# A change to a kernel

A Trainium2 kernel in raw Bass for eight cores. Each change is traced through the code before it is run; then its result is given, and at the end why.

## The inputs

From the reference program:

~~~python
D_MODEL = 1024
BATCH = 8
SEQ = 2048
DEPTH = 2
GRID_W = 64
CTX_LEN = 256
EPS = 1e-6
A_HEADS = 4
A_HEAD_DIM = 64
A_WIDTH = 2 * A_HEADS * A_HEAD_DIM
ROPE_THETA = 10000.0
ATTN_Q_BLOCK = 128
B_HEADS = 4
B_KEY_DIM = 128
B_VAL_DIM = 128
B_KEY_TOT = B_HEADS * B_KEY_DIM
B_WIDTH = B_HEADS * B_VAL_DIM
HGRN_CHUNK = 64
C_GROUPS = 4
C_GROUP_DIM = 128
C_WIDTH = C_GROUPS * C_GROUP_DIM
C_CHUNK = 128
D_WIDTH = 512
CONV_W = 3
EVEN_SPLITS = (A_WIDTH, A_WIDTH, A_WIDTH, A_WIDTH, B_KEY_TOT, B_WIDTH, B_KEY_TOT, B_KEY_TOT, B_WIDTH)
ODD_SPLITS = (C_WIDTH, C_WIDTH, C_WIDTH, D_WIDTH, D_WIDTH, D_WIDTH, D_WIDTH)
EVEN_IN = sum(EVEN_SPLITS)
ODD_IN = sum(ODD_SPLITS)
N_EVEN = (DEPTH + 1) // 2
N_ODD = DEPTH // 2
def setup_inputs(seed: int = 0) -> dict:
    key = jax.random.key(seed)
    ks = jax.random.split(key, 20)
    nrm = lambda k, shape, s: jax.random.normal(k, shape, jnp.float32) * s
    return {
        "x": nrm(ks[0], (BATCH, SEQ, D_MODEL), 1.0),
        "c": nrm(ks[1], (BATCH, D_MODEL), 1.0),
        "ctx": nrm(ks[2], (BATCH, CTX_LEN, D_MODEL), 1.0),
        "c_ctx": nrm(ks[3], (D_MODEL,), 1.0),
        "norm_gain": 1.0 + nrm(ks[4], (DEPTH, D_MODEL), 0.02),
        "ada_w": nrm(ks[5], (DEPTH, D_MODEL, 3 * D_MODEL), D_MODEL ** -0.5),
        "ada_b": nrm(ks[6], (DEPTH, 3 * D_MODEL), 0.02),
        "even_w_in": nrm(ks[7], (N_EVEN, D_MODEL, EVEN_IN), D_MODEL ** -0.5),
        "even_w_out": nrm(ks[8], (N_EVEN, A_WIDTH + B_WIDTH, D_MODEL), (A_WIDTH + B_WIDTH) ** -0.5),
        "attn_qk_gain": 1.0 + nrm(ks[9], (N_EVEN, 2, A_HEAD_DIM), 0.02),
        "attn_lambda": nrm(ks[10], (N_EVEN, 4, A_HEAD_DIM), 0.1),
        "attn_subln_gain": 1.0 + nrm(ks[11], (N_EVEN, 2 * A_HEAD_DIM), 0.02),
        "hgrn_lb_logits": nrm(ks[12], (2, N_EVEN + 1, B_KEY_TOT), 0.5),
        "hgrn_norm_gain": 1.0 + nrm(ks[13], (N_EVEN, B_VAL_DIM), 0.02),
        "odd_w_in": nrm(ks[14], (N_ODD, D_MODEL, ODD_IN), D_MODEL ** -0.5),
        "odd_w_out": nrm(ks[15], (N_ODD, C_WIDTH + D_WIDTH, D_MODEL), (C_WIDTH + D_WIDTH) ** -0.5),
        "gmlp_v_gain": 1.0 + nrm(ks[16], (N_ODD, C_WIDTH), 0.02),
        "gmlp_w_s": nrm(ks[17], (N_ODD, C_GROUPS, C_CHUNK, C_CHUNK), C_CHUNK ** -0.5),
        "gmlp_b_s": 1.0 + nrm(ks[18], (N_ODD, C_GROUPS, C_CHUNK), 0.02),
        "conv_w": nrm(ks[19], (N_ODD, CONV_W, D_WIDTH), CONV_W ** -0.5),
    }
~~~

## The kernel

This version passes the check below. Parts that the changes do not touch are left out, as marked.

~~~python
import numpy as np
import concourse.bass as bass
import concourse.mybir as mybir
from concourse.bass_utils import run_bass_kernel_spmd
from concourse.alu_op_type import AluOpType as ALU
F32 = mybir.dt.float32
BF16 = mybir.dt.bfloat16
AF = mybir.ActivationFunctionType
AX = mybir.AxisListType
D = 1024
SEQ = 2048
CTX = 256
NT = SEQ + CTX
EPS = 1e-6
LAM_INIT = 0.8 - 0.6 * 1.0
ENGINES = ("pe", "act", "dve", "pool", "sp")
class Waits:
# ... lines 18 to 20 left out
    def wait_ge(self, sem, value):
        if value > self.reached.get(sem.name, 0):
            self.reached[sem.name] = value
            self.engine.wait_ge(sem, value)
    def at(self, instruction, sem, value):
        if value > self.reached.get(sem.name, 0):
            self.reached[sem.name] = value
            instruction._wait_ge(sem, value)
        return instruction
class Use:
    def __init__(self, bank, full, before, after):
        self.bank = bank
        self.full = full
        self.before = before
        self.after = after
# ... lines 36 to 38 left out
        self.through = [0] * 8
        self.turn = 0
    def take(self, bank, readers=1):
        before = self.through[bank]
# ... lines 43 to 46 left out
        bank = banks[self.turn % len(banks)]
# ... lines 48 to 52 left out
        self.top = 0
# ... lines 54 to 62 left out
    def f32(self, *shape):
        n = int(np.prod(shape))
        off = self.top
        self.top += n
        assert self.top <= self.n, ("arena overflow", self.top, self.n)
        return self.view(self.ap[:, off:off + n], shape)
    def bf16(self, *shape):
        n = int(np.prod(shape))
        nw = (n + 1) // 2
        off = self.top
        self.top += nw
        assert self.top <= self.n, ("arena overflow", self.top, self.n)
        return self.view(self.ap[:, off:off + nw].bitcast(BF16)[:, 0:n], shape)
# ... lines 76 to 84 left out
ADA_FIRST = (2, 3, 0, 1)
ADA_LATER = ((0, 4), (0, 5), (1, 0), (1, 1), (1, 2), (1, 3), (1, 4), (1, 5))
def load_ada(k, out, l, n, sem):
    k.pool.dma_start(out=out, in_=k.adaw_d[l].rearrange("(k p) n -> p k n", p=128)[:, :, n * 512:(n + 1) * 512]).then_inc(sem, 16)
# ... lines 89 to 95 stand in the diff
            sp.dma_start(out=k.cs, in_=k.cs_d).then_inc(s["adab"], 16)
def pool_ada(k):
    pool, s = k.pool, k.s
    for i, n in enumerate(ADA_FIRST):
        load_ada(k, k.wada[i], 0, n, s["wada%d" % i])
    for g in (1, 2, 0, 3):
        pool.dma_start(out=k.wA[g], in_=k.ewA_d.rearrange("(k p) n -> p k n", p=128)[:, :, g * 512:(g + 1) * 512]).then_inc(s["wA%d" % g], 16)
    pool.memset(k.mh, -0.5)
    pool.memset(k.vaug[:, :, :, 128:130], 1.0)
def act_ada(k):
# ... lines 106 to 122 stand in the diff
    w.wait_ge(s["adab"], 32)
    for p in range(2):
        for half in range(2):
            to, of = slice(32 * half, 32 * half + 32), slice(64 * p + 32 * (1 - half), 64 * p + 32 * (1 - half) + 32)
            g_to = k.gqk[:, 64 * p + 32 * half:64 * p + 32 * half + 32].unsqueeze(1).to_broadcast([128, 16, 32])
            g_of = k.gqk[:, of].unsqueeze(1).to_broadcast([128, 16, 32])
            dve.tensor_tensor(out=k.tabC[:, :, p, to], in0=k.cs[:, :, 0:32], in1=g_to, op=ALU.mult)
            dve.scalar_tensor_tensor(out=k.tabS[:, :, p, to], in0=k.cs[:, :, 32:64], scalar=1.0 if half else -1.0, in1=g_of, op0=ALU.mult, op1=ALU.mult).then_inc(s["tab"], 1)
    dve.tensor_scalar(out=k.gS, in0=k.gS, scalar1=1.0 - LAM_INIT, scalar2=None, op0=ALU.mult)
    dve.tensor_tensor(out=k.lamb[:, 0:64], in0=k.lamb[:, 0:64], in1=k.lamb[:, 64:128], op=ALU.mult)
    dve.tensor_tensor(out=k.lamb[:, 128:192], in0=k.lamb[:, 128:192], in1=k.lamb[:, 192:256], op=ALU.mult).then_inc(s["lam"], 1)
# ... lines 134 to 164 stand in the diff
def with_q(t):
    return max(0, t - 1)
def qss_before(t):
    return 2 * t + max(0, t - 2)
def act_square_x(k, t):
    act, w, s = k.act, k.w["act"], k.s
    w.wait_ge(s["nsq"], t)
    sq = act.activation(out=k.junk, in_=k.xt[t % 3], func=AF.Square, accum_out=k.ssx[:, t:t + 1])
    w.at(sq, s["xt%d" % (t % 3)], 16 * (t // 3 + 1))
    sq.then_inc(s["nsq"], 1)
def sp_proj(k):
    sp, w, s = k.sp, k.w["sp"], k.s
# ... lines 177 to 187 stand in the diff
            w.wait_ge(s["hT"], t)
            w.wait_ge(s["xb"], t + 1)
            for c in range(8):
                mm = pe.transpose(out=pt[:, c, :], in_=k.xb[t % 2][:, c * 128:(c + 1) * 128], identity=k.identB)
            mm.then_inc(s["tr"], 1)
        if 0 <= step - 1 < N_TOK:
            t = step - 1
            lhs = k.hT[:, :, t * 128:(t + 1) * 128]
            b = 2 * (t % 2)
            w.wait_ge(s["hT"], t + 1)
            w.wait_ge(s["qk_read"], t - 1)
# ... lines 199 to 207 left out
            w.wait_ge(s["v_out"], t)
            for c in range(8):
                mm = pe.matmul(k.bank(4), lhsT=lhs[:, c, :], rhs=k.wA[2][:, c, :], start=(c == 0), stop=(c == 7))
            mm.then_inc(s["v"], 1)
            if t >= 2:
                w.wait_ge(s["wA3"], 16)
                w.wait_ge(s["g_out"], t - 2)
# ... lines 215 to 231 stand in the diff
            ev.then_inc(s["hT"], 1)
        if step + 2 < N_TOK:
            act_square_x(k, step + 2)
        if 0 <= step - 1 < N_TOK:
            t = step - 1
            b, lo = 2 * (t % 2), 0 if t >= 2 else 512
            w.wait_ge(s["qss"], qss_before(t - 1) + 1 if t else 0)
            sq = act.activation(out=k.sq[:, lo:1024], in_=k.psum[:, b:b + 2, :].rearrange("p b n -> p (b n)")[:, lo:1024], func=AF.Square)
            w.at(sq, s["qk"], t + 1)
            sq.then_inc(s["sqk"], 1)
            ev = act.copy(out=k.vaug[:, t, :, 0:128], in_=k.bank(4).rearrange("p (h n) -> p h n", n=128))
            w.at(ev, s["v"], t + 1)
            ev.then_inc(s["v_out"], 1)
            if t >= 2:
# ... lines 246 to 261 stand in the diff
            w.wait_ge(s["qk_read"], t + 1)
            w.wait_ge(s["rope_add"], with_q(t))
            w.wait_ge(s["qss"], qss_before(t + 1))
            w.wait_ge(s["qktr"], t - 1)
            f = dve.tensor_tensor(out=k.qkb[t % 2][:, 64 * lo:1024].rearrange("p (g n) -> p g n", n=64), in0=k.qc[t % 2][:, 64 * lo:1024].rearrange("p (g n) -> p g n", n=64),
# ... lines 267 to 305 stand in the diff
        if 0 <= step + 1 < N_TOK:
            t = step + 1
            r = 1 if t < 2 else 0
            w.wait_ge(s["tr"], t - 1)
            w.wait_ge(s["nmod"], t + 1)
            pool.tensor_tensor(out=k.xb[t % 2], in0=k.xt[t % 3], in1=k.bc[r][:, 0:D], op=ALU.add).then_inc(s["xb"], 1)
        if step + 2 < N_TOK:
            t = step + 2
            w.wait_ge(s["nsq"], t + 1)
            pool.tensor_scalar(out=k.ssx[:, t:t + 1], in0=k.ssx[:, t:t + 1], scalar1=1.0 / D, scalar2=EPS, op0=ALU.mult, op1=ALU.add).then_inc(s["nrs"], 1)
            w.wait_ge(s["nrs"], 2 * t + 1)
            pool.tensor_tensor(out=k.rsx[:, t:t + 1], in0=k.ssx[:, t:t + 1], in1=k.mh[:, 0:1], op=ALU.pow).then_inc(s["nrs"], 1)
# ... lines 318 to 329 stand in the diff
def acc_bank(m, t):
    return (m * 4 + t) // 3
def acc_of(k, m, t):
    c = ((m * 4 + t) % 3) * 130
    return k.psum[:, acc_bank(m, t), c:c + 130]
# ... lines 335 to 338 left out
def sp_attn(k):
    sp, w, s = k.sp, k.w["sp"], k.s
    w.wait_ge(s["qkT"], N_TOK)
    sp.dma_start(out=k.grow2[0:1, :], in_=k.ng_d[1:2, :]).then_inc(s["grow2"], 16)
    for n, (l, c) in enumerate(ADA_LATER):
        w.wait_ge(s["row2"], later_rows(n - 1))
        sp.dma_start(out=k.bias2[n % 2][0:1, :], in_=k.adab_d[l:l + 1, c * 512:(c + 1) * 512]).then_inc(s["bias%d" % (n % 2)], 16)
        if n >= 1:
            w.wait_ge(s["row2"], later_rows(n))
            sp.dma_start(out=k.mods_d[0:1, (n - 1) * 512:n * 512], in_=k.row2[(n - 1) % 2][0:1, :]).then_inc(s["mods%d" % ((n - 1) % 2)], 16)
    w.wait_ge(s["row2"], later_rows(8))
    sp.dma_start(out=k.mods_d[0:1, 7 * 512:8 * 512], in_=k.row2[1][0:1, :]).then_inc(s["mods1"], 16)
    for p in range(2):
        w.wait_ge(s["mods%d" % p], 64)
    sp.dma_start(out=k.gate_bc[0], in_=k.mods_d[0, 0:D].partition_broadcast(128)).then_inc(s["gate_bc"], 16)
# ... lines 354 to 359 stand in the diff
        mm = pe.matmul(k.bank(3 + 2 * (g % 2) + m), lhsT=k.qkT[rows, 4 + b // 4, j * 128:(j + 1) * 128], rhs=k.qkT[rows, b // 4, q0:q0 + 512], start=True, stop=True)
        w.at(mm, s["exp"], g - 1)
    mm.then_inc(s["score"], 1)
def pe_yt(k, b):
    pe, w, s = k.pe, k.w["pe"], k.s
    pyt = k.bank_bf(7)[:, 0:512].rearrange("p (t c) -> p t c", c=128)
    n = later_chunk(b + 1)
    if n is not None:
        w.wait_ge(s["row2"], later_rows(n + 1))
    w.wait_ge(s["yT"], b)
    w.wait_ge(s["ep_y"], 5 * (b + 1))
    for t in range(4):
        mm = pe.transpose(out=pyt[:, t, :], in_=k.ep_y[:, (b % 2) * 4 + t, :], identity=k.identB)
# ... lines 373 to 385 stand in the diff
                first = (m * 4 + t) % 3 == 0
                if j == 0 and b > 0 and (m, t) == (1, 2):
                    pe_score(k, g + 3)
                mm = pe.matmul(acc_of(k, m, t)[:, 0:129], lhsT=k.Et[g % 3][:, m * 512 + t * 128:m * 512 + (t + 1) * 128], rhs=k.vaug[:, j, b // 4, 0:129],
                               start=(j == 0 and first), stop=(j == N_KEYS - 1), skip_group_check=True)
                if j == 0 and first and b > 0:
                    w.at(mm, s["acc"], 3 * (b - 1) + acc_bank(m, t) + 1)
        mm.then_inc(s["pv"], 1)
        n = later_chunk(b)
        if n is not None and j < 8:
# ... lines 396 to 399 left out
            if j == 7:
                mm.then_inc(s["ada_mm"], 1)
        if b > 0 and j == 13:
            pe_yt(k, b - 1)
def act_attn(k):
    act, w, s = k.act, k.w["act"], k.s
    w.wait_ge(s["lam"], 2)
    act.activation(out=k.lamt[:, 2:4], in_=k.lamt[:, 0:2], func=AF.Exp).then_inc(s["lam_exp"], 1)
    for g in range(N_UNITS):
        w.wait_ge(s["pv"], g - 2)
# ... lines 410 to 415 stand in the diff
    dve.scalar_tensor_tensor(out=k.lamt[:, 4:5], in0=k.lamt[:, 3:4], scalar=-LAM_INIT, in1=k.lamt[:, 2:3], op0=ALU.add, op1=ALU.subtract).then_inc(s["lam"], 1)
    for b in range(N_BLOCKS):
        h, i = divmod(b, 4)
        acc = k.accS.rearrange("p (a c) -> p a c", c=130)
        w.wait_ge(s["pv"], N_KEYS * (b + 1))
        for bank, n in ((0, 390), (1, 390), (2, 260)):
# ... lines 422 to 424 left out
        dve.reciprocal(out=es[:, 0:8].unsqueeze(2), in_=acc[:, :, 128:129]).then_inc(s["ep"], 1)
# ... lines 426 to 433 left out
        for t in range(4):
            sl = (b % 2) * 4 + t
            w.wait_ge(s["ep"], 19 * b + 3 + t)
            dve.scalar_tensor_tensor(out=k.ep_f[:, 2 * sl + 1, :], in0=acc[:, t, 0:128], scalar=es[:, t:t + 1], in1=k.ep_f[:, 2 * sl, :], op0=ALU.mult, op1=ALU.add).then_inc(s["ep"], 1)
# ... lines 438 to 443 left out
        dve.tensor_scalar(out=es[:, 8:12], in0=es[:, 8:12], scalar1=1.0 / 128, scalar2=EPS, op0=ALU.mult, op1=ALU.add).then_inc(s["ep"], 1)
# ... lines 445 to 447 left out
            dve.scalar_tensor_tensor(out=k.ep_f[:, 2 * sl, :], in0=k.ep_f[:, 2 * sl + 1, :], scalar=es[:, 12 + t:13 + t], in1=k.gS, op0=ALU.mult, op1=ALU.mult).then_inc(s["ep"], 1)
        n = later_chunk(b + 1)
        if n is not None:
# ... lines 451 to 457 stand in the diff
                w.wait_ge(s["grow2"], 16)
                w.wait_ge(s["row2"], later_rows(n) + 1)
                add = dve.scalar_tensor_tensor(out=row, in0=row, scalar=1.0, in1=k.grow2[0:1, (c - 2) * 512:(c - 1) * 512], op0=ALU.add, op1=ALU.mult)
            add.then_inc(s["row2"], 1)
        w.wait_ge(s["ytr"], b + 1)
        dve.tensor_copy(out=k.yT[:, h, i * 512:(i + 1) * 512], in_=k.bank_bf(7)[:, 0:512]).then_inc(s["yT"], 1)
def pool_attn(k):
    pool, w, s = k.pool, k.w["pool"], k.s
    w.wait_ge(s["qkT"], N_TOK)
    for n in range(2):
        load_ada(k, k.wa2[n], ADA_LATER[n][0], ADA_LATER[n][1], s["wa2%d" % n])
    load_wvg(k)
# ... lines 470 to 476 stand in the diff
        pool.tensor_tensor(out=es[:, 12:16], in0=es[:, 8:12], in1=k.mh[:, 0:4], op=ALU.pow).then_inc(s["ep_y"], 1)
        w.wait_ge(s["ytr"], b - 1)
        for t in range(4):
# ... lines 480 to 543 left out
class HgrnUses:
# ... lines 545 to 548 left out
    def step(self, what, a, i):
# ... lines 550 to 578 left out
def sp_hgrn_consts(k):
    sp, w, s = k.sp, k.w["sp"], k.s
    w.wait_ge(s["score"], 8 * N_KEYS)
    for d in range(2):
        for e in range(2):
            sp.dma_start(out=k.lbl[:, d, e, :], in_=k.lbl_d[d, e].rearrange("(h p) -> p h", p=128), allow_slow_non_contiguous=True).then_inc(s["lbl"], 16)
    sp.dma_start(out=k.tri, in_=k.tri_d).then_inc(s["bconst"], 16)
    sp.dma_start(out=k.smask, in_=k.smask_d).then_inc(s["bconst"], 16)
    sp.dma_start(out=k.hgT, in_=k.hg_d.rearrange("(p o) -> p o", o=1), allow_slow_non_contiguous=True).then_inc(s["bconst"], 16)
def pe_hgrn(k):
# ... lines 589 to 592 left out
    for what, a, i in hgrn_order():
# ... lines 594 to 651 left out
        elif what == "U":
# ... lines 653 to 659 left out
            for d in range(2):
                c0 = block_tokens(pair_blocks(p)[d])[0] // 64
                for n, c in enumerate(group_chunks(i, d)):
                    half = c % 2
                    rows = slice(64 * half, 64 * half + 64)
# ... lines 665 to 693 left out
def act_hgrn(k):
# ... lines 695 to 699 left out
    for what, a, i in hgrn_order():
# ... lines 701 to 703 left out
        if what == "v":
            u = of["v", 0, i]
            w.wait_ge(s["full%d" % u.bank], u.full)
            act.copy(out=k.vtok[:, i, :], in_=k.bank(u.bank)).then_inc(s["free%d" % u.bank], 1)
# ... lines 708 to 711 left out
        elif what == "T":
# ... lines 713 to 719 left out
            act.copy(out=kt[:, :, 0:nt // 128, :], in_=pk[:, :, 0:nt // 128, :]).then_inc(s["free%d" % u.bank], 1)
# ... lines 721 to 745 left out
        elif what == "E":
            w.wait_ge(s["marg"], a + 1)
            for d in range(2):
                b = pair_blocks(p)[d]
                c0 = block_tokens(b)[0] // 64
                lo, hi = (0, nt // 64) if p else ((1, 4) if d == 0 else (0, 3))
# ... lines 752 to 754 left out
                act.activation(out=k.m[d][:, c0 + lo:c0 + hi], in_=k.marg[par][:, d, lo:hi], func=AF.Exp).then_inc(s["m"], 1)
# ... lines 756 to 762 left out
        elif what == "q":
            for d in range(2):
# ... lines 765 to 768 left out
                act.copy(out=k.qf[:, (b - 1) * 512:b * 512], in_=k.bank(u.bank)).then_inc(s["free%d" % u.bank], 1)
# ... lines 770 to 782 left out
def dve_hgrn(k):
# ... lines 784 to 790 left out
    dve.tensor_scalar(out=k.lbv[:, 0, :, :], in0=k.lbv[:, 0, :, :], scalar1=1.0, scalar2=None, op0=ALU.add).then_inc(s["lb_add"], 1)
# ... lines 792 to 795 left out
    dve.tensor_scalar(out=k.lbv[:, 2, :, :], in0=k.lbv[:, 0, :, :], scalar1=-1.0, scalar2=None, op0=ALU.add).then_inc(s["lbv"], 1)
    w.wait_ge(s["lbv"], 1)
    for what, a, i in hgrn_order():
# ... lines 799 to 803 left out
        if what == "mid":
# ... lines 805 to 816 left out
            dve.tensor_tensor(out=k.lall[:, 0:nch].unsqueeze(2), in0=G3[1][:, :, 63:64], in1=lfb[:, :, 63:64], op=ALU.add).then_inc(s["mid1"], 1)
            w.wait_ge(s["mid1"], a + 1)
            lo = 0 if p else 1
            dve.tensor_tensor(out=marg[:, 0, lo:nch].unsqueeze(2), in0=G3[0][:, lo:nch, 31:32], in1=k.lstb[0][:, cf + lo - 1:cf + nch - 1].unsqueeze(2), op=ALU.add)
            dve.tensor_tensor(out=k.lall[:, 8:8 + nch].unsqueeze(2), in0=k.lall[:, 0:nch].unsqueeze(2), in1=G3[1][:, :, 31:32], op=ALU.subtract).then_inc(s["mid2"], 1)
# ... lines 822 to 958 left out
def sp_wo0(k):
    sp, w, s = k.sp, k.w["sp"], k.s
# ... lines 961 to 964 left out
        sp.dma_start(out=k.o_stg[c % 3], in_=k.ewout_d[c * 128:(c + 1) * 128, :]).then_inc(s["wos%d" % (c % 3)], 16)
def sp_tail(k):
    sp, w, s = k.sp, k.w["sp"], k.s
# ... lines 968 to 973 left out
        sp.dma_start(out=k.o_xt[t], in_=k.x_d[t * 128:(t + 1) * 128, :]).then_inc(s["oxt%d" % t], 16)
    sp.dma_start(out=k.gate_bc[1], in_=k.mods_d[0, 3 * D:4 * D].partition_broadcast(128)).then_inc(s["gate_bc"], 16)
    sp.dma_start(out=k.bc1, in_=k.mods_d[0, D:3 * D].partition_broadcast(128)).then_inc(s["bc1"], 16)
    sp.dma_start(out=k.wsF, in_=k.ws_d.rearrange("g t s -> t g s")).then_inc(s["cconst"], 16)
    sp.dma_start(out=k.bsT, in_=k.bs_d.rearrange("g t -> t g"), allow_slow_non_contiguous=True).then_inc(s["cconst"], 16)
    sp.dma_start(out=k.vgS, in_=k.vg_d.partition_broadcast(128)).then_inc(s["cconst"], 16)
    for t in range(3):
        sp.dma_start(out=k.cwT[:, :, t], in_=k.cw_d[t].rearrange("(j p) -> p j", p=128), allow_slow_non_contiguous=True).then_inc(s["cw"], 16)
    for t in range(N_TILES):
        for u in us.o[t]:
            w.wait_ge(s["free%d" % u.bank], u.after)
        if t + 2 < N_TILES:
            sp.dma_start(out=k.o_xt[t % 2], in_=k.x_d[(t + 2) * 128:(t + 3) * 128, :]).then_inc(s["oxt%d" % (t % 2)], 16)
        sp.dma_start(out=k.out_d[t * 128:(t + 1) * 128, :], in_=k.xnew[t % 3]).then_inc(s["xst%d" % (t % 3)], 16)
    for c in range(8):
# ... lines 989 to 992 left out
        sp.dma_start(out=k.o_stg[c % 3], in_=k.owout_d[c * 128:(c + 1) * 128, :]).then_inc(s["wos%d" % (c % 3)], 16)
# ... lines 994 to 996 left out
    for i in range(4):
        sp.dma_start(out=k.xr[i], in_=k.out_d[i * 128:(i + 1) * 128, :]).then_inc(s["xr%d" % i], 16)
    for i in range(N_TILES):
        for u in uc.out[i]:
            w.wait_ge(s["free%d" % u.bank], u.after)
        sp.dma_start(out=k.out_d[i * 128:(i + 1) * 128, :], in_=k.xr[i % 4]).then_inc(s["store%d" % (i % 4)], 16)
        if i >= 1 and i + 3 < N_TILES:
            w.wait_ge(s["store%d" % ((i - 1) % 4)], 16 * ((i - 1) // 4 + 1))
            sp.dma_start(out=k.xr[(i - 1) % 4], in_=k.out_d[(i + 3) * 128:(i + 4) * 128, :]).then_inc(s["xr%d" % ((i - 1) % 4)], 16)
    for p in range(4):
        w.wait_ge(s["store%d" % p], 64)
def pe_tail(k):
# ... lines 1009 to 1011 left out
    for t in range(N_TILES + 3):
# ... lines 1013 to 1055 left out
        if 0 <= t - 1 < N_TILES:
            i, u = t - 1, us.t[t - 1]
            pt = k.bank_bf(u.bank).rearrange("p (j c) -> p j c", c=128)
# ... lines 1059 to 1063 left out
def act_tail(k):
# ... lines 1065 to 1067 left out
    for t in range(N_TILES + 3):
        if 0 <= t - 2 < N_TILES:
            i, u = t - 2, us.t[t - 2]
            pt = k.bank_bf(u.bank).rearrange("p (j c) -> p j c", c=128)
            ev = act.copy(out=k.h1[:, :, i * 128:(i + 1) * 128], in_=pt)
            w.at(ev, s["full%d" % u.bank], u.full)
            ev.then_inc(s["free%d" % u.bank], 1)
        if t < N_TILES:
            w.wait_ge(s["free%d" % us.o[t][0].bank], us.o[t][0].after)
            sq = act.activation(out=k.xm[t % 2], in_=k.xnew[t % 3], func=AF.Square, accum_out=k.t_stat[:, 0, t:t + 1])
            w.at(sq, s["free%d" % us.o[t][1].bank], us.o[t][1].after)
            sq.then_inc(s["t_sum"], 1)
        if 0 <= t - 2 < N_TILES:
# ... lines 1081 to 1084 left out
            ev = act.activation(out=k.c_gu[p], in_=k.bank(us.u[i].bank), func=AF.Gelu)
            w.at(ev, s["full%d" % us.u[i].bank], us.u[i].full)
            ev.then_inc(s["free%d" % us.u[i].bank], 1)
            w.wait_ge(s["c_vn"], i - 1)
            ev = act.activation(out=k.c_gv[p], in_=k.bank(us.v[i].bank), func=AF.Gelu)
            w.at(ev, s["full%d" % us.v[i].bank], us.v[i].full)
            ev.then_inc(s["free%d" % us.v[i].bank], 1)
            w.wait_ge(s["c_u"], i - 1)
            ev = act.activation(out=k.c_sg[p], in_=k.bank(us.g[i].bank), func=AF.Tanh, scale=0.5)
            w.at(ev, s["full%d" % us.g[i].bank], us.g[i].full)
            ev.then_inc(s["free%d" % us.g[i].bank], 1)
        if 0 <= t - 3:
            i, u = t - 3, us.y[t - 3]
            ev = act.copy(out=k.yT[:, 0:4, i * 128:(i + 1) * 128], in_=k.bank_bf(u.bank)[:, 0:512].rearrange("p (g c) -> p g c", c=128))
            w.at(ev, s["full%d" % u.bank], u.full)
            ev.then_inc(s["free%d" % u.bank], 1)
def dve_tail(k):
    dve, w, s = k.dve, k.w["dve"], k.s
    us = TailUses(k.bk["dve"])
    for t in range(N_TILES + 3):
        if t < N_TILES:
            for n in range(2):
# ... lines 1107 to 1112 left out
                dve.tensor_tensor(out=k.xnew[t % 3][:, n * 512:(n + 1) * 512], in0=k.bank(u.bank), in1=k.o_xt[t % 2][:, n * 512:(n + 1) * 512], op=ALU.add).then_inc(s["free%d" % u.bank], 1)
# ... lines 1114 to 1116 left out
        if 0 <= t - 3:
# ... lines 1118 to 1123 left out
            for g in range(4):
                ev = dve.scalar_tensor_tensor(out=k.c_y[i % 2][:, g * 128:(g + 1) * 128], in0=ps[:, g, :], scalar=k.bsT[:, g:g + 1], in1=k.c_gu[i % 2][:, g * 128:(g + 1) * 128], op0=ALU.add, op1=ALU.mult)
            ev.then_inc(s["free%d" % u.bank], 1)
# ... lines 1127 to 1131 left out
        if 0 <= t - 2 < N_TILES:
# ... lines 1133 to 1140 left out
            dve.tensor_scalar(out=k.c_st[:, i, 1:2], in0=k.c_st[:, i, 0:1], scalar1=1.0 / 512, scalar2=EPS, op0=ALU.mult, op1=ALU.add).then_inc(s["c_ms"], 1)
            w.wait_ge(s["free%d" % u.bank], u.after - 1)
            dve.scalar_tensor_tensor(out=sg, in0=sg, scalar=1.0, in1=k.bank(u.bank), op0=ALU.add, op1=ALU.mult).then_inc(s["free%d" % u.bank], 1)
            w.wait_ge(s["c_rs"], i + 1)
            dve.scalar_tensor_tensor(out=k.c_vn[i % 2], in0=gv, scalar=k.c_st[:, i, 2:3], in1=k.vgS, op0=ALU.mult, op1=ALU.mult).then_inc(s["c_vn"], 1)
def pool_tail(k):
# ... lines 1147 to 1152 left out
    for t in range(N_TILES + 2):
        if t < N_TILES:
            w.wait_ge(s["t_sum"], t + 1)
            pool.tensor_scalar(out=k.t_stat[:, 1, t:t + 1], in0=k.t_stat[:, 0, t:t + 1], scalar1=1.0 / D, scalar2=EPS, op0=ALU.mult, op1=ALU.add).then_inc(s["t_ms"], 1)
            w.wait_ge(s["t_ms"], t + 1)
            pool.tensor_tensor(out=k.t_stat[:, 2, t:t + 1], in0=k.t_stat[:, 1, t:t + 1], in1=k.mhalf, op=ALU.pow).then_inc(s["t_rstd"], 1)
# ... lines 1159 to 1161 left out
            pool.tensor_tensor(out=k.xm[t % 2], in0=k.xs[t % 2], in1=k.bc1[:, 0:D], op=ALU.add).then_inc(s["xm"], 1)
# ... lines 1163 to 1166 left out
        if 0 <= t - 2:
            i = t - 2
            w.wait_ge(s["c_ms"], i + 1)
            pool.tensor_tensor(out=k.c_st[:, i, 2:3], in0=k.c_st[:, i, 1:2], in1=k.mhalf, op=ALU.pow).then_inc(s["c_rs"], 1)
# ... lines 1171 to 1208 left out
def act_conv(k):
# ... lines 1210 to 1212 left out
    for n in range(17):
        if n < 16:
# ... lines 1215 to 1217 left out
            ev = act.copy(out=k.d_csb[n % 2], in_=k.bank(u.bank))
            w.at(ev, s["full%d" % u.bank], u.full)
            ev.then_inc(s["free%d" % u.bank], 1)
# ... lines 1221 to 1225 left out
        if n < 16:
# ... lines 1227 to 1229 left out
            ev = act.activation(out=k.d_sgd[n % 2], in_=k.bank(u.bank), func=AF.Silu)
            w.at(ev, s["full%d" % u.bank], u.full)
            ev.then_inc(s["free%d" % u.bank], 1)
def dve_conv(k):
# ... lines 1234 to 1236 left out
    for n in range(17):
# ... lines 1238 to 1244 left out
        if n >= 1:
            m = n - 1
            w.wait_ge(s["conv0"], m + 1)
            dve.scalar_tensor_tensor(out=k.cvt[m % 4], in0=zcols(k, m, 1), scalar=k.cwT[:, m // 4, 1:2], in1=k.cvt[m % 4], op0=ALU.mult, op1=ALU.add).then_inc(s["conv1"], 1)
# ... lines 1249 to 1254 left out
        if n >= 1:
# ... lines 1256 to 1258 left out
            dve.scalar_tensor_tensor(out=k.cvt[m % 4], in0=zcols(k, m, 2), scalar=k.cwT[:, m // 4, 2:3], in1=k.cvt[m % 4], op0=ALU.mult, op1=ALU.add).then_inc(s["conv2"], 1)
# ... lines 1260 to 1264 left out
    for i in range(N_TILES):
        for n in range(2):
# ... lines 1267 to 1270 left out
            dve.tensor_tensor(out=xr, in0=k.bank(u.bank), in1=xr, op=ALU.add).then_inc(s["free%d" % u.bank], 1)
# ... lines 1272 to 1292 left out
def lay_out(k, nc):
    NW = (nc.sbuf_bytes_remaining - 2048) // 4
    AR = Arena(nc.alloc_sbuf_tensor("arena", [128, NW], F32).ap())
    k.hT = AR.bf16(8, NT)
# ... lines 1297 to 1299 left out
    k.identF, k.cvT, k.gqk, k.lamb, k.gS = AR.f32(128), AR.f32(8, 2), AR.f32(128), AR.f32(256), AR.f32(128)
    PACK = AR.top - PK
    AR.top = PK
    k.pack = AR.f32(PACK)
    k.identB = AR.bf16(128)
# ... lines 1305 to 1307 left out
    AR.top = GB + D
    k.lbl, k.tri, k.smask, k.hgT = AR.f32(2, 2, 4), AR.f32(2, 128), AR.f32(512), AR.f32(1)
    assert AR.top <= P_TOP
    AR.top = P_TOP
    k.wA = [AR.bf16(8, 512) for _ in range(4)]
    QK = AR.top
    k.qkT = AR.bf16(8, NT)
    k.vaug = AR.bf16(18, 4, 130)
    GA = AR.top
    k.gateA = AR.bf16(16, 512)
    k.lamt, k.mh = AR.f32(8), AR.f32(16)
    k.csT = AR.bf16(8, 2)
    T = AR.top
    k.ssx, k.rsx = AR.f32(18), AR.f32(18)
    k.qss, k.qrs = [AR.f32(16) for _ in range(2)], [AR.f32(16) for _ in range(2)]
    T1 = AR.top
# ... lines 1324 to 1334 stand in the diff
    AR.top = GB
    k.bc[0] = AR.f32(2 * D)
    AR.top = GA + 2 * D
    k.bc[1] = AR.f32(2 * D)
    AR.top = YT
    k.tabC, k.tabS = AR.f32(16, 2, 64), AR.f32(16, 2, 64)
    k.xt, k.xb = [AR.f32(D) for _ in range(3)], [AR.bf16(D) for _ in range(2)]
    assert AR.top <= YT + 4 * SEQ
    AR.top = T
    k.Et = [AR.bf16(1024) for _ in range(3)]
    k.accS, k.ep_f, k.ep_y = AR.f32(8 * 130), AR.f32(16, 128), AR.bf16(8, 128)
    k.ep_s = [AR.f32(16) for _ in range(2)]
    AR.top = YT + 2 * SEQ
    k.grow2, k.bias2, k.row2 = AR.f32(D), [AR.f32(512) for _ in range(2)], [AR.f32(512) for _ in range(2)]
    AR.top = P_TOP + 4 * D
    k.wa2 = [AR.bf16(8, 512) for _ in range(2)]
    assert AR.top <= QK
    AR.top = P_TOP
    k.Smid = [AR.bf16(32, 128) for _ in range(2)]
    AR.top = P_TOP
# ... lines 1355 to 1377 left out
    AR.top = 0
# ... lines 1379 to 1381 left out
    AR.top = 0
    wD23 = [AR.bf16(4, 8, 128) for _ in range(2)]
    AR.top = P_TOP
# ... lines 1385 to 1390 left out
    AR.top = XT
    k.wD = [wD0, AR.bf16(4, 8, 128)] + wD23
    AR.top = WB
    k.o_wo = [AR.bf16(D) for _ in range(6)]
    Z = AR.top
    AR.top = HG_TOP
    k.o_wo += [AR.bf16(D) for _ in range(2)]
    AR.top = Z
# ... lines 1399 to 1415 left out
    AR.top = Z
# ... lines 1417 to 1453 left out
def sp_program(k):
# ... lines 1455 to 1458 left out
    stage_end(k, "sp")
    sp_wo0(k)
    sp_tail(k)
def build(debug=False):
    nc = bass.Bass("TRN2", target_bir_lowering=False)
    k = Kernel()
    def din(name, shape, dt=F32):
        return nc.dram_tensor(name, list(shape), dt, kind="ExternalInput").ap()
# ... lines 1467 to 1473 stand in the diff
    k.ewA_d = din("even_w_A", [D, 2048])
    k.ewB_d = din("even_w_B", [4, 128, 3 * 8 * 128])
    k.ewV_d = din("even_w_V", [128, 8 * 512])
    k.ewG_d = din("even_w_G", [128, 8 * 512])
    k.ewout_d = din("even_w_out", [D, D])
    k.lbl_d = din("lb_logits", [2, 2, 512])
    k.hg_d = din("hgrn_g", [128])
    k.owC_d = din("odd_w_C", [128, 3 * 8 * 512])
    k.owD_d = din("odd_w_D", [4, 128, 4 * 8 * 128])
    k.owout_d = din("odd_w_out", [D, D])
# ... lines 1484 to 1493 left out
    k.psum = nc.alloc_psum_tensor("psum", [128, 8, 512], F32).ap()
    k.bank = lambda i: k.psum[:, i, :]
    k.bank_bf = lambda i: k.psum[:, i, :].bitcast(BF16)
    k.s = Semaphores(nc)
    k.pe, k.act, k.dve, k.pool, k.sp = nc.tensor, nc.scalar, nc.vector, nc.gpsimd, nc.sync
# ... lines 1499 to 1507 left out
def _consts():
# ... lines 1509 to 1512 left out
    rows = SEQ // 64
    row = np.repeat(np.arange(rows, dtype=f32), 64)
# ... lines 1515 to 1527 left out
    _CONST.update(identF=ident, cos_sin=np.ascontiguousarray(cos_sin), tri=tri, smask=smask)
    return _CONST
def make_in_maps(x, c, ctx, c_ctx, norm_gain, ada_w, ada_b, even_w_in, even_w_out, attn_qk_gain,
                 attn_lambda, attn_subln_gain, hgrn_lb_logits, hgrn_norm_gain, odd_w_in, odd_w_out,
                 gmlp_v_gain, gmlp_w_s, gmlp_b_s, conv_w):
    f = lambda a: np.ascontiguousarray(np.asarray(a, dtype=np.float32))
    ewin = f(even_w_in)[0]
    rows = lambda a: f(a.reshape(8, 128, -1).transpose(1, 0, 2).reshape(128, -1))
    ewB = f(np.stack([np.concatenate([rows(ewin[:, g * 512 + h * 128:g * 512 + (h + 1) * 128]) for g in (4, 6, 7)], axis=1) for h in range(4)]))
    owin = f(odd_w_in)[0]
    owC = f(np.concatenate([rows(owin[:, g * 512:(g + 1) * 512]) for g in range(3)], axis=1))
# ... lines 1539 to 1545 stand in the diff
    ident = const.pop("identF")
    shared.update(const)
    vecs = np.tile(np.concatenate([f(attn_qk_gain)[0].reshape(128), f(attn_lambda)[0].reshape(256), f(attn_subln_gain)[0]])[None], (128, 1))
    x = f(x)
# ... lines 1550 to 1566 left out
~~~

## The check

Each version is built for the chip and then run in the instruction-level simulator with its race detector on. The run must end, and the outputs must be finite and agree with the reference within bounds. A version can fail by a data race, a semaphore race, a deadlock, NaN or inf, wrong values, a read of memory that it has not written, or a refusal by the build. The simulator fills memory that was never written with NaN and refuses most reads of bytes that still belong to an earlier tile.

## Change 1, to the kernel above

~~~diff
--- before.py
+++ after.py
@@ -89,7 +89,7 @@
 def sp_ada(k):
     sp, w, s = k.sp, k.w["sp"], k.s
     sp.dma_start(out=k.pack, in_=k.pack_d).then_inc(s["consts"], 16)
-    sp.dma_start(out=k.adab[0:2, :], in_=k.rows_d).then_inc(s["adab"], 16)
+    sp.dma_start(out=k.adab, in_=k.rows_d.partition_broadcast(128)).then_inc(s["adab"], 16)
     for t in range(3):
         sp.dma_start(out=k.xt[t], in_=norm_source(k, t)).then_inc(s["xt%d" % t], 16)
         if t == 0:
@@ -106,17 +106,15 @@
     act, w, s = k.act, k.w["act"], k.s
     w.wait_ge(s["consts"], 16)
     act.activation(out=k.csT, in_=k.cvT, func=AF.Silu).then_inc(s["csT"], 1)
-    for i, n in enumerate(ADA_FIRST):
-        if i < 2:
-            act_square_x(k, i)
-        w.wait_ge(s["bc_mm"], 2 * i + 1)
-        act.copy(out=k.bc[1][:, n * 512:(n + 1) * 512], in_=k.bank(4 + (2 * i) % 4)).then_inc(s["bc_ctx"], 1)
+    for t in range(2):
+        act_square_x(k, t)
 def dve_ada(k):
     dve, w, s = k.dve, k.w["dve"], k.s
     w.wait_ge(s["consts"], 16)
     dve.tensor_copy(out=k.identB, in_=k.identF)
+    w.wait_ge(s["csT"], 1)
     for r in range(2):
-        cp = dve.tensor_copy(out=k.sel[0:2, r, :], in_=k.identF[0:2, r:r + 1].to_broadcast([2, 128]))
+        cp = dve.tensor_copy(out=k.csB[:, r, :, :], in_=k.csT[:, :, r:r + 1].to_broadcast([128, 8, 128]))
     cp.then_inc(s["tab"], 1)
     dve.tensor_scalar(out=k.gqk[:, 0:64], in0=k.gqk[:, 0:64], scalar1=0.125, scalar2=None, op0=ALU.mult).then_inc(s["tab"], 1)
     w.wait_ge(s["tab"], 2)
@@ -134,31 +132,29 @@
     w.wait_ge(s["lam"], 1)
     dve.tensor_reduce(out=k.lamt[:, 0:1], in_=k.lamb[:, 0:64], op=ALU.add, axis=AX.X)
     dve.tensor_reduce(out=k.lamt[:, 1:2], in_=k.lamb[:, 128:192], op=ALU.add, axis=AX.X).then_inc(s["lam"], 1)
+    dve.tensor_scalar(out=k.adab[:, D:2 * D], in0=k.adab[:, D:2 * D], scalar1=1.0, scalar2=None, op0=ALU.add).then_inc(s["row"], 1)
+    w.wait_ge(s["row"], 1)
     for i, n in enumerate(ADA_FIRST):
-        row = k.Rrow[0:2, n * 512:(n + 1) * 512]
-        w.wait_ge(s["ada_mm"], i + 1)
-        add = dve.tensor_tensor(out=row, in0=k.bank(i)[0:2, :], in1=k.adab[0:2, n * 512:(n + 1) * 512], op=ALU.add)
-        if n >= 2:
-            add.then_inc(s["row"], 1)
-            w.wait_ge(s["row"], 2 * i + 1)
-            add = dve.scalar_tensor_tensor(out=row, in0=row, scalar=1.0, in1=k.adab[0:2, n * 512 + D:(n + 1) * 512 + D], op0=ALU.add, op1=ALU.mult)
-        add.then_inc(s["row"], 1)
-        w.wait_ge(s["bc_mm"], 2 * i + 2)
-        dve.tensor_copy(out=k.bc[0][:, n * 512:(n + 1) * 512], in_=k.bank(4 + (2 * i + 1) % 4)).then_inc(s["bc_x"], 1)
+        cols = slice(n * 512, (n + 1) * 512)
+        for r in (1, 0):
+            m = 2 * i + 1 - r
+            w.wait_ge(s["ada_mm"], m + 1)
+            add = dve.tensor_tensor(out=k.bc[r][:, cols], in0=k.bank(m), in1=k.adab[:, cols], op=ALU.add)
+            if n < 2:
+                add.then_inc(s["bc"], 1)
+            else:
+                add.then_inc(s["row"], 1)
+                w.wait_ge(s["row"], m + 2)
+                dve.tensor_tensor(out=k.bc[r][:, cols], in0=k.bc[r][:, cols], in1=k.adab[:, D + n * 512:D + (n + 1) * 512], op=ALU.mult).then_inc(s["bc"], 1)
 def pe_ada(k):
     pe, w, s = k.pe, k.w["pe"], k.s
-    w.wait_ge(s["csT"], 1)
+    w.wait_ge(s["tab"], 1)
     for i, n in enumerate(ADA_FIRST):
         w.wait_ge(s["wada%d" % i], 16)
-        for c in range(8):
-            mm = pe.matmul(k.bank(i)[0:2, :], lhsT=k.csT[:, c, :], rhs=k.wada[i][:, c, :], start=(c == 0), stop=(c == 7))
-        mm.then_inc(s["ada_mm"], 1)
-        w.wait_ge(s["tab"], 1)
-        w.wait_ge(s["row"], (2, 4, 5, 6)[i])
         for r in (1, 0):
-            m = 2 * i + (1 - r)
-            w.wait_ge(s["bc_ctx" if r else "bc_x"], i - 1)
-            pe.matmul(k.bank(4 + m % 4), lhsT=k.sel[0:2, r, :], rhs=k.Rrow[0:2, n * 512:(n + 1) * 512], start=True, stop=True).then_inc(s["bc_mm"], 1)
+            for c in range(8):
+                mm = pe.matmul(k.bank(2 * i + 1 - r), lhsT=k.csB[:, r, c, :], rhs=k.wada[i][:, c, :], start=(c == 0), stop=(c == 7))
+            mm.then_inc(s["ada_mm"], 1)
 N_TOK = 18
 def norm_source(k, t):
     return k.ctx_d[t * 128:(t + 1) * 128, :] if t < 2 else k.x_d[(t - 2) * 128:(t - 1) * 128, :]
@@ -177,11 +173,24 @@
     for t in range(3, N_TOK):
         w.wait_ge(s["xb"], t - 2)
         sp.dma_start(out=k.xt[t % 3], in_=norm_source(k, t)).then_inc(s["xt%d" % (t % 3)], 16)
+def pe_qk_transpose(k, t):
+    pe, w, s = k.pe, k.w["pe"], k.s
+    pt = k.bank_bf(7).rearrange("p (c n) -> p c n", n=128)
+    w.wait_ge(s["qkT"], t)
+    w.wait_ge(s["qkb"], t + 1)
+    for c in range(0 if t >= 2 else 4, 8):
+        mm = pe.transpose(out=pt[:, c, :], in_=k.qkb[t % 2][:, c * 128:(c + 1) * 128], identity=k.identB)
+    mm.then_inc(s["qktr"], 1)
+def act_qk_out(k, t):
+    act, w, s = k.act, k.w["act"], k.s
+    lo = 0 if t >= 2 else 4
+    ev = act.copy(out=k.qkT[:, lo:8, t * 128:(t + 1) * 128], in_=k.bank_bf(7).rearrange("p (c n) -> p c n", n=128)[:, lo:8, :])
+    w.at(ev, s["qktr"], t + 1)
+    ev.then_inc(s["qkT"], 1)
 def pe_proj(k):
     pe, w, s = k.pe, k.w["pe"], k.s
-    w.wait_ge(s["bc_ctx"], 4)
-    w.wait_ge(s["bc_x"], 4)
-    for step in range(N_TOK + 2):
+    w.wait_ge(s["bc"], 8)
+    for step in range(N_TOK + 1):
         if step < N_TOK:
             t = step
             pt = k.bank_bf(6).rearrange("p (c n) -> p c n", n=128)
@@ -215,17 +224,11 @@
                 for c in range(8):
                     mm = pe.matmul(k.bank(5), lhsT=lhs[:, c, :], rhs=k.wA[3][:, c, :], start=(c == 0), stop=(c == 7))
                 mm.then_inc(s["g"], 1)
-        if 0 <= step - 2:
-            t = step - 2
-            pt = k.bank_bf(7).rearrange("p (c n) -> p c n", n=128)
-            w.wait_ge(s["qkT"], t)
-            w.wait_ge(s["qkb"], t + 1)
-            for c in range(0 if t >= 2 else 4, 8):
-                mm = pe.transpose(out=pt[:, c, :], in_=k.qkb[t % 2][:, c * 128:(c + 1) * 128], identity=k.identB)
-            mm.then_inc(s["qktr"], 1)
+        if 0 <= step - 3:
+            pe_qk_transpose(k, step - 3)
 def act_proj(k):
     act, w, s = k.act, k.w["act"], k.s
-    for step in range(N_TOK + 2):
+    for step in range(N_TOK + 1):
         if step < N_TOK:
             ev = act.copy(out=k.hT[:, :, step * 128:(step + 1) * 128], in_=k.bank_bf(6).rearrange("p (c n) -> p c n", n=128))
             w.at(ev, s["tr"], step + 1)
@@ -246,16 +249,45 @@
                 ev = act.activation(out=k.gateA[:, t - 2, :], in_=k.bank(5), func=AF.Silu)
                 w.at(ev, s["g"], t - 1)
                 ev.then_inc(s["g_out"], 1)
-        if 0 <= step - 2:
-            t = step - 2
-            lo = 0 if t >= 2 else 4
-            ev = act.copy(out=k.qkT[:, lo:8, t * 128:(t + 1) * 128], in_=k.bank_bf(7).rearrange("p (c n) -> p c n", n=128)[:, lo:8, :])
-            w.at(ev, s["qktr"], t + 1)
-            ev.then_inc(s["qkT"], 1)
+        if 0 <= step - 3:
+            act_qk_out(k, step - 3)
 def dve_proj(k):
     dve, w, s = k.dve, k.w["dve"], k.s
     w.wait_ge(s["tab"], 6)
     for step in range(-1, N_TOK + 2):
+        if step + 1 < N_TOK:
+            t = step + 1
+            r = 1 if t < 2 else 0
+            w.wait_ge(s["bc"], 8)
+            m = dve.scalar_tensor_tensor(out=k.xt[t % 3], in0=k.xt[t % 3], scalar=k.rsx[:, t:t + 1], in1=k.bc[r][:, D:2 * D], op0=ALU.mult, op1=ALU.mult)
+            w.at(m, s["nrs"], 2 * t + 2)
+            m.then_inc(s["nmod"], 1)
+        if 0 <= step - 1 < N_TOK:
+            t = step - 1
+            b, lo = 2 * (t % 2), 0 if t >= 2 else 8
+            pq = k.psum[:, b:b + 2, :].rearrange("p b (g n) -> p b g n", n=64)
+            c4 = k.qc[t % 2].rearrange("p (b g n) -> p b g n", b=2, n=64)
+            d4 = k.qd.rearrange("p (b g n) -> p b g n", b=2, n=64)
+            w.wait_ge(s["qkb"], t - 1)
+            red = dve.tensor_reduce(out=k.qss[t % 2][:, lo:16], in_=k.sq[:, 64 * lo:1024].rearrange("p (g n) -> p g n", n=64), op=ALU.add, axis=AX.X)
+            w.at(red, s["sqk"], t + 1)
+            red.then_inc(s["qss"], 1)
+            if t >= 2:
+                for p in range(2):
+                    dve.tensor_tensor(out=c4[:, p], in0=pq[:, p], in1=k.tabC[:, t - 2, p, :].unsqueeze(1).to_broadcast([128, 8, 64]), op=ALU.mult)
+            w.wait_ge(s["qss"], qss_before(t) + 1)
+            dve.tensor_scalar(out=k.qss[t % 2][:, lo:16], in0=k.qss[t % 2][:, lo:16], scalar1=1.0 / 64, scalar2=EPS, op0=ALU.mult, op1=ALU.add).then_inc(s["qss"], 1)
+            if t < 2:
+                dve.tensor_tensor(out=c4[:, 1], in0=pq[:, 1], in1=k.gqk[:, 64:128].unsqueeze(1).to_broadcast([128, 8, 64]), op=ALU.mult).then_inc(s["qk_read"], 1)
+            else:
+                w.wait_ge(s["rope_add"], with_q(t) - 1)
+                for p in range(2):
+                    for half in range(2):
+                        d = dve.tensor_tensor(out=d4[:, p, :, 32 * half:32 * half + 32], in0=pq[:, p, :, 32 - 32 * half:64 - 32 * half],
+                                              in1=k.tabS[:, t - 2, p, 32 * half:32 * half + 32].unsqueeze(1).to_broadcast([128, 8, 32]), op=ALU.mult)
+                d.then_inc(s["qk_read"], 1)
+                w.wait_ge(s["qk_read"], t + 1)
+                dve.tensor_tensor(out=k.qc[t % 2][:, 512:1024], in0=k.qc[t % 2][:, 512:1024], in1=k.qd[:, 512:1024], op=ALU.add).then_inc(s["qss"], 1)
         if 0 <= step - 2:
             t = step - 2
             lo = 0 if t >= 2 else 8
@@ -267,39 +299,6 @@
                                   in1=k.qrs[t % 2][:, lo:16].unsqueeze(2).to_broadcast([128, 16 - lo, 64]), op=ALU.mult)
             w.at(f, s["qrs"], t + 1)
             f.then_inc(s["qkb"], 1)
-        if step + 1 < N_TOK:
-            t = step + 1
-            r = 1 if t < 2 else 0
-            w.wait_ge(s["bc_ctx" if r else "bc_x"], 4)
-            m = dve.scalar_tensor_tensor(out=k.xt[t % 3], in0=k.xt[t % 3], scalar=k.rsx[:, t:t + 1], in1=k.bc[r][:, D:2 * D], op0=ALU.mult, op1=ALU.mult)
-            w.at(m, s["nrs"], 2 * t + 2)
-            m.then_inc(s["nmod"], 1)
-        if 0 <= step - 1 < N_TOK:
-            t = step - 1
-            b, lo = 2 * (t % 2), 0 if t >= 2 else 8
-            red = dve.tensor_reduce(out=k.qss[t % 2][:, lo:16], in_=k.sq[:, 64 * lo:1024].rearrange("p (g n) -> p g n", n=64), op=ALU.add, axis=AX.X)
-            w.at(red, s["sqk"], t + 1)
-            red.then_inc(s["qss"], 1)
-            w.wait_ge(s["qkb"], t - 1)
-            pq = k.psum[:, b:b + 2, :].rearrange("p b (g n) -> p b g n", n=64)
-            c4 = k.qc[t % 2].rearrange("p (b g n) -> p b g n", b=2, n=64)
-            if t < 2:
-                dve.tensor_tensor(out=c4[:, 1], in0=pq[:, 1], in1=k.gqk[:, 64:128].unsqueeze(1).to_broadcast([128, 8, 64]), op=ALU.mult).then_inc(s["qk_read"], 1)
-            else:
-                d4 = k.qd.rearrange("p (b g n) -> p b g n", b=2, n=64)
-                for p in range(2):
-                    dve.tensor_tensor(out=c4[:, p], in0=pq[:, p], in1=k.tabC[:, t - 2, p, :].unsqueeze(1).to_broadcast([128, 8, 64]), op=ALU.mult)
-                w.wait_ge(s["rope_add"], with_q(t) - 1)
-                for p in range(2):
-                    for half in range(2):
-                        d = dve.tensor_tensor(out=d4[:, p, :, 32 * half:32 * half + 32], in0=pq[:, p, :, 32 - 32 * half:64 - 32 * half],
-                                              in1=k.tabS[:, t - 2, p, 32 * half:32 * half + 32].unsqueeze(1).to_broadcast([128, 8, 32]), op=ALU.mult)
-                d.then_inc(s["qk_read"], 1)
-            w.wait_ge(s["qss"], qss_before(t) + 1)
-            dve.tensor_scalar(out=k.qss[t % 2][:, lo:16], in0=k.qss[t % 2][:, lo:16], scalar1=1.0 / 64, scalar2=EPS, op0=ALU.mult, op1=ALU.add).then_inc(s["qss"], 1)
-            if t >= 2:
-                w.wait_ge(s["qk_read"], t + 1)
-                dve.tensor_tensor(out=k.qc[t % 2][:, 512:1024], in0=k.qc[t % 2][:, 512:1024], in1=k.qd[:, 512:1024], op=ALU.add).then_inc(s["qss"], 1)
 def pool_proj(k):
     pool, w, s = k.pool, k.w["pool"], k.s
     for step in range(-2, N_TOK + 1):
@@ -318,12 +317,12 @@
         if 0 <= step - 1 < N_TOK:
             t = step - 1
             lo = 0 if t >= 2 else 8
+            w.wait_ge(s["qss"], qss_before(t) + 2)
+            w.wait_ge(s["qkb"], t - 1)
+            pool.tensor_tensor(out=k.qrs[t % 2][:, lo:16], in0=k.qss[t % 2][:, lo:16], in1=k.mh[:, lo:16], op=ALU.pow).then_inc(s["qrs"], 1)
             if t >= 2:
                 w.wait_ge(s["qk_read"], t + 1)
                 pool.tensor_tensor(out=k.qc[t % 2][:, 0:512], in0=k.qc[t % 2][:, 0:512], in1=k.qd[:, 0:512], op=ALU.add).then_inc(s["rope_add"], 1)
-            w.wait_ge(s["qss"], qss_before(t) + 2)
-            w.wait_ge(s["qkb"], t - 1)
-            pool.tensor_tensor(out=k.qrs[t % 2][:, lo:16], in0=k.qss[t % 2][:, lo:16], in1=k.mh[:, lo:16], op=ALU.pow).then_inc(s["qrs"], 1)
 N_BLOCKS = 16
 N_KEYS = 18
 N_UNITS = N_BLOCKS * N_KEYS
@@ -354,6 +353,7 @@
 def pe_score(k, g):
     pe, w, s = k.pe, k.w["pe"], k.s
     b, j = divmod(g, N_KEYS)
+    w.wait_ge(s["qkT"], max(j + 1, 6) if b == 0 else N_TOK)
     q0 = CTX + (b % 4) * 512
     for m in range(2):
         rows = slice(64 * m, 64 * m + 64)
@@ -373,13 +373,19 @@
     mm.then_inc(s["ytr"], 1)
 def pe_attn(k):
     pe, w, s = k.pe, k.w["pe"], k.s
-    w.wait_ge(s["qkT"], N_TOK)
+    w.wait_ge(s["v_out"], N_TOK)
+    w.wait_ge(s["g_out"], N_TOK - 2)
+    w.wait_ge(s["hT"], N_TOK)
+    w.wait_ge(s["qk_read"], N_TOK)
     for g in range(2):
         pe_score(k, g)
+    pe_qk_transpose(k, N_TOK - 2)
     for g in range(N_UNITS):
         b, j = divmod(g, N_KEYS)
         if g + 2 < N_UNITS and (j != 1 or b == 0):
             pe_score(k, g + 2)
+        if g == 9:
+            pe_qk_transpose(k, N_TOK - 1)
         w.wait_ge(s["exp"], g + 1)
         for m in range(2):
             for t in range(4):
@@ -410,6 +416,10 @@
         e = act.activation(out=k.Et[g % 3], in_=k.psum[:, 3 + 2 * (g % 2):5 + 2 * (g % 2), :].rearrange("p b n -> p (b n)"), func=AF.Exp)
         w.at(e, s["score"], g + 1)
         e.then_inc(s["exp"], 1)
+        if g == 1:
+            act_qk_out(k, N_TOK - 2)
+        if g == 10:
+            act_qk_out(k, N_TOK - 1)
 def dve_attn(k):
     dve, w, s = k.dve, k.w["dve"], k.s
     w.wait_ge(s["lam_exp"], 1)
@@ -451,7 +461,7 @@
             row, (l, c) = k.row2[n % 2][0:1, :], ADA_LATER[n]
             w.wait_ge(s["bias%d" % (n % 2)], 16 * (n // 2 + 1))
             w.wait_ge(s["mods%d" % (n % 2)], 16 * (n // 2))
-            w.wait_ge(s["ada_mm"], 5 + n)
+            w.wait_ge(s["ada_mm"], 9 + n)
             add = dve.tensor_tensor(out=row, in0=k.bank(7)[0:1, :], in1=k.bias2[n % 2][0:1, :], op=ALU.add)
             if l == 1 and c in (2, 3):
                 add.then_inc(s["row2"], 1)
@@ -470,7 +480,7 @@
     for b in range(N_BLOCKS):
         n = later_chunk(b)
         if n is not None and n + 2 < len(ADA_LATER):
-            w.wait_ge(s["ada_mm"], 5 + n)
+            w.wait_ge(s["ada_mm"], 9 + n)
             load_ada(k, k.wa2[n % 2], ADA_LATER[n + 2][0], ADA_LATER[n + 2][1], s["wa2%d" % (n % 2)])
         es = k.ep_s[b % 2]
         w.wait_ge(s["ep"], 19 * b + 15)
@@ -1324,11 +1334,8 @@
     k.sq, k.qc, k.qd = AR.f32(1024), [AR.f32(1024) for _ in range(2)], AR.f32(1024)
     assert AR.top == T1 + 4 * D
     k.qkb, k.junk = [AR.bf16(1024) for _ in range(2)], AR.bf16(1024)
-    k.sel = AR.f32(2, 128)
     AR.top = T1
-    k.adab, k.cs = AR.f32(3 * D), AR.f32(16, 64)
-    AR.top = GA
-    k.Rrow = AR.f32(2 * D)
+    k.adab, k.cs, k.csB = AR.f32(3 * D), AR.f32(16, 64), AR.bf16(2, 8, 128)
     AR.top = QK
     k.wada = [AR.bf16(8, 512) for _ in range(4)]
     k.bc = [None, None]
@@ -1467,7 +1474,7 @@
     k.x_d = din("x", [SEQ, D])
     k.ctx_d = din("ctx", [CTX, D])
     k.pack_d = din("pack", [128, 656])
-    k.rows_d = din("rows", [2, 3 * D])
+    k.rows_d = din("rows", [3 * D])
     k.ng_d = din("norm_gain", [2, D])
     k.adaw_d = din("ada_w", [2, D, 3 * D])
     k.adab_d = din("ada_b", [2, 3 * D])
@@ -1539,7 +1546,7 @@
     owD = f(np.stack([np.concatenate([rows(owin[:, 1536 + g * 512 + j * 128:1536 + g * 512 + (j + 1) * 128]) for g in range(4)], axis=1) for j in range(4)]))
     shared = dict(
         norm_gain=f(norm_gain), ada_w=f(ada_w), ada_b=f(ada_b), even_w_A=f(ewin[:, 0:2048]), even_w_B=ewB, even_w_V=rows(ewin[:, 2560:3072]), even_w_G=rows(ewin[:, 4096:4608]), even_w_out=f(even_w_out)[0],
-        rows=f(np.tile(np.concatenate([f(ada_b)[0, 0:2 * D], f(norm_gain)[0]])[None], (2, 1))),
+        rows=np.concatenate([f(ada_b)[0, 0:2 * D], f(norm_gain)[0]]),
         lb_logits=f(hgrn_lb_logits), hgrn_g=f(hgrn_norm_gain)[0], odd_w_C=owC, odd_w_D=owD, odd_w_out=f(odd_w_out)[0],
         v_gain=f(gmlp_v_gain)[0], w_s=f(gmlp_w_s)[0], b_s=f(gmlp_b_s)[0], conv_w=f(conv_w)[0])
     const = dict(_consts())
~~~

### Trace

1. The hunks in order.
   - `sp_ada`: `adab` is loaded as a 128-partition broadcast of a 1-D `rows_d`.
   - `act_ada`: the four `bc[1]` copies go, leaving two squares.
   - `dve_ada`: `sel` becomes `csB`; `bc[r]` is formed straight from banks 0-7 using semaphores `row`, `bc`, `ada_mm`.
   - `pe_ada`: 8 groups of 8 matmuls go into banks 0-7.
   - `pe_proj`/`act_proj`: the qk transpose moves to `step - 3`; helpers are added; 19 steps remain.
   - `dve_proj`: order becomes modulate, then tile `step-1`, then the final multiply of tile `step-2`.
   - `pool_proj`: `qrs` comes before `rope_add`.
   - `pe_score`, `pe_attn`, `act_attn`: attention starts before all of `qkT`; tiles 16 and 17 are transposed inside it.
   - `ada_mm` waits go from `5 + n` to `9 + n`.
   - Layout: `sel` and `Rrow` go; `csB` follows `cs`. The host `rows` becomes flat.

2. Does the new broadcast arithmetic match? `csB[:, r, c, :]` repeats column `csT[:, c, r]` 128 times, so bank `2i+1-r` holds the same row on every partition. For n = 2 the add takes `adab[1024:1536]`, already increased by 1, and the multiply takes `adab[2048:2560]`, the gain. This is the old `(row + 1) * gain`. `rows_d` has 3072 elements, and `vg_d.partition_broadcast(128)` is another 1-D broadcast. `adab` still reaches 32 (pack row plus `cs`).

3. Counts. `row`: the +1 gives 1; the four adds with n >= 2 (m = 0..3) give 2, 3, 4, 5, and each wait is `m + 2`. `bc` gets 4 + 4 = 8. `ada_mm` gets 8, so later chunk n reaches 9 + n. `tab` totals 1 + 1 + 4 = 6. All agree. PE writes each bank once, and DVE waits `m + 1` before reading it; the next writers sit behind `w.wait_ge(s["bc"], 8)`.

4. Does `csB` collide? From T1: `adab` 0-3072 words, `cs` to 4096, `csB` (2048 bf16) to 5120. `qkb` occupies 4096-5120 and `junk` 5120-5632. The early squares write `junk`, which abuts `csB` without touching it. `qkb` is first written by DVE after its `ada_mm` waits to 8, so PE has read `csB`. `sq` is written by ACT only after a projection matmul, behind `bc` 8, so `adab` reads are over. PE's wait on `tab` 1 follows both copies in DVE's strict FIFO, and DVE waited `csT` first.

5. `dve_proj` order, middle step 10. Modulate takes t = 11 and needs `nrs` 24 from pool step 9. For t = 9, `qkb >= 8` precedes the writes of `qss[1]` and `qc[1]`, so the multiply of tile 7 is done. `qss_before(9) = 25`; the wait for 26 covers tile 8's add, which read `qd`, before `qd` is rewritten; `rope_add >= 7` covers the Pool read of tile 8. The multiply of tile 8 follows, its `qss` need (25) already met. First trips: t = 0, 1 take the `gqk` branch with `lo = 8`, and `qss` grows by 2 per tile. The counts close.

6. Could the shift by one step deadlock? PE step s needs `qkb >= s-2`, that is tile s-3, multiplied at DVE step s-1, which needs `sqk` from ACT step s-1 and matmuls from PE step s-1. The multiply of tile s-2 needs `qktr >= s-3`, given by PE step s-1. Pool `qrs` of tile s-1 needs `qkb >= s-2`, DVE step s-1. No cycle. At the last step, 18, tile 15 is transposed; 16 and 17 are left for attention.

7. Attention counts and bank 7. Block 0 reads query tiles 2-5, hence `max(j + 1, 6)`; key tile j needs j + 1. `pe_qk_transpose(16)` follows score 1 and ACT drains it after exp 1; tile 17 goes at g = 9 and drains after exp 10, before score 17 is issued at g = 15. `later_chunk` is not printed, but DVE consumes only `later_chunk(b + 1)` with b >= 0, so nothing would evacuate a chunk in block 0; bank 7 is reused from g = 18 on, after `exp >= 19`. No cycle here.

8. PSUM at the join. Scores use banks 3-6, accumulators 0-2. `qk_read` 18 covers banks 0-3: DVE's `red` waits `sqk`, so ACT's squares are included. `v_out`, `g_out`, `hT` cover 4, 5, 6. Banks close.

9. SBUF at the join: the removed wait was `w.wait_ge(s["qkT"], N_TOK)` at the head of `pe_attn`. It also ordered everything in `exp` behind the end of projection. What does exp 0 write? `k.Et` starts at `AR.top = T`, three of 512 words: `Et[0]` is T to T+512. From T: `ssx` and `rsx` take 36 words, `qss` T+36 to T+68, `qrs` T+68 to T+100, `sq` T+100 to T+1124, `qc[0]` from T+1124. So `Et[0]` covers `qss` and `qrs`.

10. Are those bytes dead by exp 0? At DVE step 18 the order is: d of tile 17, which increments `qk_read` to 18; the add on `qc[1]`; then the multiply of tile 16, reading `k.qrs[0]`. Step 19 multiplies tile 17, reading `k.qrs[1]`, after `rope_add` 16. Pool's power of tile 17 reads `qss[1]` and writes `qrs[1]`, gated by `qss`, not by anything PE waits for. On the other side, score 0 waits `v_out`, `g_out`, `hT`, `qk_read` 18 and `qkT` 6, and exp 0 waits `score` 1 and `pv` at a negative value.

11. Does ACT's own history close it? Its last projection action is `act_qk_out(15)`, which waits `qktr` 16, hence `qkb` 16: tile 15 only. `lam` is an early count. The first ACT wait that implies tile 16's multiply is `act_qk_out(16)`, placed after exp 1. Tile 17's multiply is implied only at g = 10. So exp 0's write of `Et[0]` is unordered with DVE's reads of `qrs` for tiles 16 and 17 and with Pool's power of tile 17.

12. Remaining `Et`: exp 1 writes T+512 to T+1024, inside `sq`, whose last read precedes `qk_read` 18. exp 2 writes T+1024 to T+1536, reaching `qc[0]`; `act_qk_out(16)` before it implies tile 16's multiply read it. Only `Et[0]` is exposed.

13. Could a barrier between the stages hide this? The program lines joining them are left out. The new explicit waits at the head of `pe_attn` would be needless with one, and the printed lines show none.

14. Weighing: arithmetic, counts, banks and progress close. The one open place is `Et[0]` over `qss`/`qrs`, with no ordering on any printed path, so the race detector should report it; corrupted scales for the last key tiles would come second. The forecast is a data race in SBUF.

Verdict before the run: it fails with a data race (chance of passing: 6 in 100).

### Result

The version failed with a data race.

~~~text
RaceCondition: Single-core race (core 0)
WRITE(arena) without proper synchronization with prior op READ(arena) which is Pool instruction #101, but this WRITE is only synchronized with Pool instructions through #100.
Prior Instruction I-12914 :  PL TensorTensor out=[dt.float32@arena_set+46476:[[52703, 128], [1, 16]]] in=[dt.float32@arena_set+46444:[[52703, 128], [1, 16]], dt.float32@arena_set+46368:[[52703, 128], [1, 16]]] op=AluOpType.pow  update:S[qrs]++1
Current Instruction I-8081 : ACT Activation wait:S[score]>=1 out=[dt.bfloat16@arena_set+92784:[[105406, 128], [1, 1024]]] in=[dt.float32@psum_set+1536:[[4096, 128], [1, 1024]], 0, 1, 0] func=ActivationFunctionType.Exp  update:S[exp]++1
~~~

## Trying a fix

Steps 9 to 11 found it: T is 46392 words, so exp 0 writes 46392 to 46904. Prior I-12914 is tile 17's Pool power, reading `qss[1]` at 46444 and writing `qrs[1]` at 46476. ACT must wait for `qkb` 18, which follows both.

~~~diff
--- before.py
+++ after.py
@@ -412,4 +412,5 @@
     w.wait_ge(s["lam"], 2)
     act.activation(out=k.lamt[:, 2:4], in_=k.lamt[:, 0:2], func=AF.Exp).then_inc(s["lam_exp"], 1)
+    w.wait_ge(s["qkb"], N_TOK)
     for g in range(N_UNITS):
         w.wait_ge(s["pv"], g - 2)
~~~

The eighteenth `qkb` follows tile 17's multiply, which waits for `qrs` 18 and `rope_add` 16, so Pool's power and both multiplies precede exp 0. That multiply needs only `qktr` 16, given in projection by tile 15's transpose, so no cycle arises. No space or count moves. Later `Et`, `accS` and `ep_f` writes stay behind the same history. Left-out lines and `later_chunk` are the remaining risk. Chance of passing: 88 in 100.

The patched version passed the check.

The pass confirms that the order after `qkb` 18 closes the reported race, with no deadlock in the simulator; the patched version was not run on a chip. "needs only `qktr` 16" is false: tile 17's multiply also waits for `qk_read` 18, `rope_add` 16, `qss` and `qrs` 18. The patch cures the fault, giving up the overlap of exp 0 with that multiply. The same wait at the head of `pe_attn` would order exp 0 too, but would also hold back the first scores (not run).

## Why change 1 failed

The rule that decides the case is the message's: nothing orders the write after an earlier read of the same bytes. The Trainium skill, in "Trainium Architecture — The Big Picture", calls unsynchronised access to one memory by independent engines a real hazard.

Before the change, `w.wait_ge(s["qkT"], N_TOK)` in `pe_attn`, and ACT's own drain of tile 17 before `act_attn`, put `Et[0]` after every use of `qss` and `qrs`. A chip could scale the last tiles' queries and keys with exponentials (not run).

The trace in hindsight. Steps 9 to 11 decided it: the removed `qkT` wait, the layout from T, and the absence of any ACT wait before exp 0 that implies tile 17's power.

Step 2 is false in "(pack row plus cs)": `pack` increments `consts`, and the 32 on `adab` comes from the `rows_d` broadcast and `cs`. The total stands.

Step 10 is false in "gated by `qss`, not by anything PE waits for": the power also waits for `qkb` 16, for which PE waits before it transposes tile 15. That count comes before the power and does not show that it has run, so the conclusion stands.

Step 7 rested on the left-out `later_chunk`. Step 13 rested on left-out lines joining the stages; the message settles that no barrier orders this pair. The message does not name the `qrs` reads by DVE that step 11 adds; the patched version orders exp 0 after them too.

To carry over. When a change lets the next stage start before the previous stage's last tiles finish, take each buffer the early instructions write, list the old buffers at those addresses, and check that a wait or an explicit drain covers the last access by every engine (the writing engine's own too, unless it is TensorE), small statistics included.
